# A change to a kernel

A Trainium2 kernel in raw Bass. Each change is traced through the code before it is run; then its result is given, and at the end why.

## The inputs

From the reference program:

~~~python
D_MODEL = 1024
BATCH = 1
SEQ = 256
DEPTH = 2
N_META = 16
DEEPNORM_ALPHA = (2 * DEPTH) ** 0.25
DEEPNORM_BETA = (8 * DEPTH) ** -0.25
LN_EPS = 1e-5
RG_WIDTH = 1344
RG_BLOCKS = 8
RG_BLOCK_W = RG_WIDTH // RG_BLOCKS
RG_CONV_W = 4
RG_C = 8.0
GLA_HEADS = 4
GLA_DK = D_MODEL // 2 // GLA_HEADS
GLA_DV = D_MODEL // GLA_HEADS
GLA_QK = GLA_HEADS * GLA_DK
GLA_VD = GLA_HEADS * GLA_DV
GLA_RANK = 16
GLA_TAU = 16.0
GLA_CHUNK = 64
GLA_PAD = (-N_META) % GLA_CHUNK
D_FF = 3584
N_EXPERTS = 8
TOP_K = 2
N_REC = (DEPTH + 1) // 2
N_GLA = DEPTH // 2
DEPTH_2 = 1
CHUNK = 64
Q_BLOCK = 128
EPS = 1e-6
MLA_HEADS = 8
MLA_NOPE = 64
MLA_ROPE = 32
MLA_QK = MLA_NOPE + MLA_ROPE
MLA_V = 64
MLA_Q_LORA = 384
MLA_KV_LORA = 256
ROPE_THETA = 10000.0
DIFF_HEADS = 4
DIFF_HEAD_DIM = 64
DIFF_V = 2 * DIFF_HEAD_DIM
REL_BUCKETS = 32
REL_MAX_DIST = 128
MIX_WIDTH = MLA_HEADS * MLA_V + DIFF_HEADS * DIFF_V
IN_WIDTH = sum(IN_WIDTHS)
IN_SPLITS = np.cumsum(IN_WIDTHS)[:-1].tolist()
N_GROUPS = 4
def setup_inputs(seed=0):
    out = dict(first_inputs(seed))
    for name, value in second_inputs(seed + 1).items():
        if name != "x":
            out[name + "_2"] = value
    return out
def setup_inputs(seed=0):
    import zlib
    import numpy as np
    out = dict(_drawn_inputs(seed))
    spreads = {}
    factors = {'rg_b_gates': 8.0,
     'gla_b_gate': 3.771,
     'gla_norm_g': 8.0,
     'b_ada_2': 2.726,
     'norm1_g_2': 6.603,
     'mla_cq_g_2': 8.0,
     'mla_ckv_g_2': 8.0,
     'mla_q_g_2': 8.0,
     'mla_k_g_2': 8.0,
     'diff_q_g_2': 8.0,
     'diff_k_g_2': 8.0,
     'lambda_q1_2': 8.0,
     'lambda_k1_2': 7.549,
     'lambda_q2_2': 8.0,
     'lambda_k2_2': 5.703,
     'diff_subln_g_2': 4.345,
     'norm2_g_2': 2.77,
     'b_rg_2': 7.099,
     'b_re_2': 8.0}
    for name, (base, spread) in spreads.items():
        noise = np.random.default_rng([zlib.crc32(name.encode()), seed]).standard_normal(out[name].shape)
        drawn = base * np.exp(spread * noise) if base else spread * noise
        out[name] = __import__('jax').numpy.asarray(drawn.astype(out[name].dtype))
    for name, factor in factors.items():
        out[name] = (out[name] * factor).astype(out[name].dtype)
    return out
~~~

## The kernel

This version passes the check below. Parts that the changes do not touch are left out, as marked.

~~~python
from contextlib import ExitStack
import math
import numpy as np
import concourse.bass as bass
from concourse import mybir
F32 = mybir.dt.float32
F32R = mybir.dt.float32r
I32 = mybir.dt.int32
U32 = mybir.dt.uint32
ALU = mybir.AluOpType
ACT = mybir.ActivationFunctionType
AX = mybir.AxisListType
# ... lines 13 to 16 left out
CW = 2048
NRAW, NSPL = 4, 3
NRING, CAP = 13, 64
# ... lines 20 to 26 stand in the diff
         (8, 24), (12, 25), (16, 26), (23, 27), (32, 28), (46, 29), (64, 30), (91, 31)]
TILES = [(2, 16, 0), (0, 128, 16), (1, 128, 144)]
XTILES = [(0, 128, 16), (1, 128, 144)]
QTILES = [(0, 128, 0), (1, 128, 128)]
C_ID, C_CM, C_SM, C_AM, C_IF, C_UP, C_IO, C_END = 0, 128, 256, 528, 912, 928, 1056, 1312
# ... lines 32 to 49 left out
    def up(self, *keys, by=1):
        self.n += by
        for key in keys:
            self.value[key] = self.n
        return by
    def label(self, key):
        self.value[key] = self.n
    def at(self, *key):
        return 1 if Sig.counting else self.value[key]
# ... lines 59 to 64 left out
    def take(self, e, *key):
        while self.back[self.turn] is None:
            self.turn = (self.turn + 1) % 8
        i = self.turn
        self.turn = (i + 1) % 8
        for sig, *mark in self.back[i]:
            e.wait_ge(sig.s, sig.at(*mark))
        self.back[i] = None
        assert not Sig.counting or key not in self.of, key
        self.of[key] = i
        return self.ps[i]
    def give(self, key, *backs):
        self.back[self.of[key]] = backs
# ... lines 78 to 89 left out
    def __init__(self, raw, hi, lo, pe, name=""):
        self.raw, self.hi, self.lo, self.pe, self.name = raw, hi, lo, pe, name
        self.chunks, self.split, self.index, self.stop, self.kept = [], [], {}, None, set()
    def add(self, key, rows, n, pieces, split=True, zero=False, keep=False):
        i = len(self.chunks)
        if keep:
            self.kept.add(i)
        if split:
            self.split.append(i)
        self.index[key] = i
        self.chunks.append((key, rows, n, pieces, len(self.split) - 1 if split else None, zero))
# ... lines 101 to 103 left out
def build(nc, d, out):
    ctx = ExitStack()
    sem = lambda name: ctx.enter_context(nc.semaphore(name))
    sb = lambda name, shape, dt=F32: ctx.enter_context(nc.sbuf_tensor(name, shape, dt))
    pe, act, dve, pool = (Sig(sem(f"s_{n}_done")) for n in ("pe", "act", "dve", "pool"))
    bank = Banks([ctx.enter_context(nc.psum_tensor(f"ps{i}", [128, 512], F32)) for i in range(8)])
    landed = {n: Sig(sem(f"s_{n}_in")) for n in (
        "ident", "x", "vec", "row", "cst", "ln0", "ln1", "ln2", "ln3", "rw1", "rw2", "wgu", "bgr", "ngb", "pos0", "pos1",
        "posr", "relb", "small", "br", "out")}
    M = Stream([Sig(sem(f"s_raw{i}_in")) for i in range(NRAW)], Sig(sem("s_hi")), Sig(sem("s_lo")), pe)
    cst = sb("cst", [128, C_END])
    with ExitStack() as own:
        right = lambda name, shape, dt=F32: own.enter_context(nc.sbuf_tensor(name, shape, dt, side="right"))
        xh = right("xh", [128, 8, T], F32R)
        xl = right("xl", [128, 8, T], F32R)
        raw = right("raw", [128, NRAW, CW])
# ... lines 120 to 123 left out
    right = lambda name, shape, dt=F32: ctx.enter_context(nc.sbuf_tensor(name, shape, dt, side="right"))
# ... lines 125 to 140 left out
    colA = sb("colA", [128, 128])
    colB = sb("colB", [128, 18])
    modc = sb("modc", [128, 48])
    row1 = sb("row1", [128, 512])
    flags = sb("flags", [128, 2], I32)
    idn = cst[:, C_ID:C_ID + 128]
    def by_rows(w, o, m, n):
        return lambda s: [(s.rearrange("p (k n) -> p k n", k=m), w[:, o:o + n].rearrange("(k p) n -> p k n", p=128))]
# ... lines 149 to 151 left out
    wgt, w_ada = d["rg_w_gates"][0], d["w_ada_2"][0]
    n_ada = iter(range(24))
# ... lines 154 to 161 stand in the diff
            a, b = wgt[:, 2 * j].rearrange("g c n -> c g n"), wgt[:, 2 * j + 1].rearrange("g c n -> c g n")
# ... lines 163 to 165 left out
    for j in range(6):
        M.add(("xr", j), 128, 8 * 224, by_rows(w_rg, 1344 + 224 * j, 8, 224))
    for j in range(4):
# ... lines 169 to 197 stand in the diff
        return [("u", 0)] + [y for e_ in range(ne) for y in [("u", e_ + 1)] * (e_ + 1 < ne) + [("d", e_)]]
    def plan_first(S, key):
        w_in, w_out = d["moe_w_in"][0], d["moe_w_out"][0]
        def chunk(x, u, nm, gi, j):
            if nm == "d":
                part = lambda v: w_out[bass.ds(v, 1), 256 * j:256 * j + 256, :].rearrange("e (p k) n -> p (e k) n", p=128)
                m = 2
            else:
                o, n = GROUPS[gi]
                o, m = o + (3584 if nm == "u" else 0), 1
                part = lambda v: w_in[bass.ds(v, 1), 128 * j:128 * j + 128, o:o + n].rearrange("e (k p) n -> p (e k) n", p=128)
# ... lines 209 to 255 left out
    main.pe, main.act, main.dve, main.S, main.bank = pe, act, dve, R1, bank
    second = Main()
    second.pe, second.act, second.dve, second.S, second.bank = pe, act, dve, R2, bank
    ROUNDS1, ROUNDS2 = ("m1b", "m1c", "m1d"), ("m2b", "m2c", "m2d")
    again1, again2 = Again("m1", NRING1, plan_first, ROUNDS1), Again("m2", NRING, plan_pairs, ROUNDS2)
    at = [0]
# ... lines 262 to 266 left out
# ... lines 267 to 273 stand in the diff
# ... lines 274 to 366 left out
    def weights(e, S, key):
        i = S.index[key]
        _, rows, n, _, s, _ = S.chunks[i]
        if s is None:
            e.wait_ge(S.raw[i % NRAW].s, S.raw[i % NRAW].at(i))
            return raw[0:rows, i % NRAW, 0:n]
        e.wait_ge(S.lo.s, S.lo.at(s))
        return whi[0:rows, s % NSPL, 0:n], wlo[0:rows, s % NSPL, 0:n]
    def used(S, key):
        return ("used", S.index[key])
    def split_hi(e, S, s):
# ... lines 378 to 382 left out
        if s >= NSPL:
            e.wait_ge(S.pe.s, S.pe.at("used", S.split[s - NSPL]))
        e.activation(whi[0:rows, s % NSPL, 0:n], raw[0:rows, i % NRAW, 0:n], ACT.Copy).then_inc(S.hi.s, S.hi.up((s,)))
# ... lines 386 to 389 left out
        ins = e.tensor_tensor(wlo[:, s % NSPL, a], raw[:, i % NRAW, a], whi[:, s % NSPL, a].bitcast(F32), ALU.subtract)
# ... lines 391 to 394 left out
    def split_lo(e, S, s):
# ... lines 396 to 398 left out
        _, rows, n, _, _, _ = S.chunks[i]
        e.wait_ge(S.hi.s, S.hi.at(s))
        e.tensor_tensor(wlo[0:rows, s % NSPL, 0:n], raw[0:rows, i % NRAW, 0:n], whi[0:rows, s % NSPL, 0:n].bitcast(F32),
                        ALU.subtract).then_inc(S.lo.s, S.lo.up((s,)))
    def load_chunks(e, S, begin, end):
        for i in range(begin, end):
            _, rows, n, pieces, s, zero = S.chunks[i]
            k = i % NRAW
            if first <= i < first + NRAW:
# ... lines 408 to 414 stand in the diff
            if zero:
                e.wait_ge(pool.s, pool.at("zero", i))
            slot = raw[0:rows, k, 0:n]
            for dst, src in pieces(slot):
                e.dma_start(dst, src).then_inc(S.raw[k].s, S.raw[k].up((i,), by=16))
# ... lines 420 to 426 left out
    def act_turn(e, key, tiles, nk, hi, gain=None, begin=0):
        c0, c1 = min(c for _, _, c in tiles), max(c + n for _, n, c in tiles)
        for k in range(begin, nk):
            p, o = bank(key, k)[:, c0:c1], hi[:, k, c0:c1]
            e.wait_ge(pe.s, pe.at(key, "T", k))
            if gain is not None and gain(k) is not None:
                e.activation(o, p, ACT.Copy, scale=gain(k)).then_inc(act.s, act.up((key, "hi", k)))
            else:
                e.activation(o, p, ACT.Copy).then_inc(act.s, act.up((key, "hi", k)))
    def dve_turn(e, key, tiles, nk, hi, lo, gain=None, begin=0):
# ... lines 437 to 477 left out
    def dve_rsqrt(e, y, x, tmp, *keys):
# ... lines 479 to 489 left out
# ... lines 490 to 528 stand in the diff
        for a, (x, start, stop) in enumerate(parts):
# ... lines 530 to 533 left out
    def pe_last_two(e, key, acc, front, wkeys, x, meta, tiles=XTILES):
        w = [[a.rearrange("p (i n) -> p i n", i=2) for a in weights(e, M, k)] for k in wkeys]
# ... lines 536 to 540 left out
        for t, n, cc in tiles:
# ... lines 542 to 546 left out
            ins.then_inc(pe.s, pe.up((key, "tile", t), *(used(M, k) for k in wkeys)))
# ... lines 548 to 580 left out
    def act_ln_tiles(e, key, first, between):
        e.wait_ge(dve.s, dve.at(key, "stat", 0))
        for t, n, _ in first:
            c = place[t]
            e.activation(h[0:n, t, :], h[0:n, t, :], ACT.Identity, bias=rs[0:n, 0, c:c + 1], scale=rs[0:n, 1, c:c + 1]).then_inc(
                act.s, act.up((key, "norm", 0)))
        between()
        e.wait_ge(dve.s, dve.at(key, "stat", 1))
        e.activation(h[:, 1, 0:512], h[:, 1, 0:512], ACT.Identity, bias=rs[:, 0, 2:3], scale=rs[:, 1, 2:3]).then_inc(
            act.s, act.up((key, "norm", 1)))
# ... lines 591 to 602 left out
    def pe_turn_tiles(e, key, norm, tiles, nk, ahead, back=None):
# ... lines 604 to 678 left out
    def pe_spin_apart(e, key, n, width=512):
# ... lines 680 to 682 left out
    def pe_setup(e):
        e.wait_ge(landed["ident"].s, landed["ident"].at("all"))
        pe_spin_apart(e, "x0", 14, 128)
        e.wait_ge(landed["x"].s, landed["x"].at("all"))
        pe_turn(e, "x0", src_h, TILES, 8)
    def pe_vectors(e):
        e.wait_ge(landed["vec"].s, landed["vec"].at("all"))
# ... lines 690 to 695 left out
        e.wait_ge(landed["row"].s, landed["row"].at("all"))
        e.transpose(p[:, 0:128], rowA, idn)
        e.transpose(p[:, 128:146], rowB, cst[0:18, C_ID:C_ID + 18]).then_inc(pe.s, pe.up(("col",)))
        bank.give(("col",), (dve, "col"))
    def act_setup(e):
        act_turn(e, "x0", TILES, 5, xh)
        e.wait_ge(M.raw[0].s, M.raw[0].at(0))
        for key, a in XR0:
            e.activation(whi[:, 0, a], raw[:, 0, a], ACT.Copy).then_inc(M.hi.s, M.hi.up(key))
# ... lines 705 to 708 left out
        e.activation(sp[:, 0, :], lam, ACT.Abs).then_inc(act.s, act.up())
# ... lines 710 to 719 stand in the diff
            e.tensor_tensor(wlo[:, 0, a], raw[:, 0, a], whi[:, 0, a].bitcast(F32), ALU.subtract).then_inc(M.lo.s, M.lo.up(key))
# ... lines 721 to 726 left out
        e.tensor_copy(colA[:, :], bank("col")[:, 0:128]).then_inc(dve.s, dve.up())
# ... lines 728 to 730 left out
    def pe_rg_in(e, key, back):
        for j in range(6):
# ... lines 733 to 737 left out
            for i in range(2):
# ... lines 739 to 747 left out
                ins.then_inc(pe.s, pe.up((key, m), used(M, (key, j))) if i else pe.up((key, m)))
# ... lines 749 to 751 left out
    def pe_rg(e):
        pe_rg_in(e, "xr", "conv")
        for j in range(4):
            wh, wl = (w.rearrange("p (g k n) -> p g k n", g=2, k=3) for w in weights(e, M, ("gt", j)))
            e.wait_ge(dve.s, dve.at("xc", 3 * j + 2))
            for mt in range(3):
                for g in range(2):
# ... lines 759 to 763 left out
# ... lines 764 to 771 stand in the diff
            wh, wl = (w.rearrange("p (i n) -> p i n", i=2) for w in weights(e, M, ("ro", j)))
            for i in range(2):
                m = 2 * j + i
                e.wait_ge(dve.s, dve.at("y", m))
                for t, n, cc in XTILES:
# ... lines 777 to 780 left out
            ins.then_inc(pe.s, pe.up(used(M, ("ro", j))))
# ... lines 782 to 787 left out
    def act_rg(e):
        s = NSPL
        def behind(m):
            e.wait_ge(dve.s, dve.at("conv", m))
            e.activation(xch[:, m, :], X2[:, m, :], ACT.Copy).then_inc(act.s, act.up(("xc", m)))
# ... lines 793 to 964 left out
    def router_load(e, sig, *srcs):
        o = 0
        for s, m in srcs:
            e.dma_start(rwr[:, :, o:o + m], s.rearrange("(k p) n -> p k n", p=128)).then_inc(sig.s, sig.up(("all",), by=16))
# ... lines 969 to 972 left out
    def pe_ffn(e):
        e.wait_ge(landed["cst"].s, landed["cst"].at("all"))
        for j in range(14):
            for nm in "gu":
                wh, wl = (w.rearrange("p (k n) -> p k n", k=8) for w in weights(e, M, ("ffn", nm, j)))
                for i in range(2):
                    p = bank.take(e, "f" + nm, 2 * j + i)[:, 0:T]
                    for k in range(8):
                        if j == 0 and nm == "g" and i == 0:
                            e.wait_ge(dve.s, dve.at("x1", "lo", k))
                        ins = mm3(e, p, wh[:, k, 128 * i:128 * i + 128], wl[:, k, 128 * i:128 * i + 128], xh[:, k, :], xl[:, k, :],
# ... lines 984 to 998 stand in the diff
            wh, wl = (w.rearrange("p (i n) -> p i n", i=2) for w in weights(e, M, ("ffn", "d", j)))
            for i in range(2):
                f = 2 * j + i
                e.wait_ge(dve.s, dve.at("fa", f))
                for t, n, cc in XTILES:
                    for q in range(2):
                        mm3(e, acc[t, q][0:n, :], fah[:, f, cc:cc + n], fal[:, f, cc:cc + n],
# ... lines 1006 to 1011 stand in the diff
# ... lines 1012 to 1014 left out
    def act_ffn(e, s):
        e.wait_ge(pe.s, pe.at("end_rg"))
        e.wait_ge(dve.s, dve.at("end_rg"))
        for j in range(14):
# ... lines 1019 to 1021 left out
            for f in (2 * j, 2 * j + 1):
                g = fsg[:, f % 4, :]
                e.wait_ge(pe.s, pe.at("fg", f))
# ... lines 1025 to 1035 stand in the diff
        s += 1
# ... lines 1037 to 1039 left out
    def dve_ffn(e, s):
        e.wait_ge(pe.s, pe.at("end_rg"))
        e.wait_ge(act.s, act.at("end_rg"))
        for j in range(14):
# ... lines 1044 to 1053 left out
                e.tensor_copy(fam[:, f, :], g[:, 0:32]).then_inc(dve.s, dve.up(("fa", f)))
# ... lines 1055 to 1063 stand in the diff
        split_lo(e, M, s)
# ... lines 1065 to 1071 left out
    def pool_gla(e):
        e.wait_ge(pe.s, pe.at("ln1", "tile", 1))
        e.dma_start(bgr[:, :], d["gla_b_gate"][0].rearrange("(a n) -> a n", a=4)).then_inc(landed["bgr"].s, landed["bgr"].up(("all",), by=16))
# ... lines 1075 to 1077 left out
        e.dma_start(wgu, d["gla_w_gate_up"][0]).then_inc(landed["wgu"].s, landed["wgu"].up(("all",), by=16))
# ... lines 1079 to 1081 left out
    def pe_chan(e, key, j, first=None):
# ... lines 1083 to 1090 left out
    def pe_tokm(e, key, j, tiles, n, tx=None):
        wh, wl = (w.rearrange("p (k n) -> p k n", k=8) for w in weights(e, M, (key, j)))
        for t, nt, cc in tiles:
# ... lines 1094 to 1098 left out
            ins.then_inc(pe.s, pe.up((key, j, t), used(M, (key, j))))
            bank.give((key, j, t), (act, key, j, t))
    def pe_rows_out(e, key, acc, tiles, tx, chunks):
        for j in range(chunks):
# ... lines 1103 to 1110 left out
            ins.then_inc(pe.s, pe.up((key,), used(M, (key, j))))
    def pe_gla(e):
        wh, wl = (w.rearrange("p (k n) -> p k n", k=8) for w in weights(e, M, ("gz", 0)))
        p = bank.take(e, "gz")[0:16, 0:T]
        for k in range(8):
            e.wait_ge(dve.s, dve.at("x2", "lo", k))
# ... lines 1117 to 1124 stand in the diff
        bank.give(("bg",), (dve, "bgT"))
        e.wait_ge(act.s, act.at("zT"))
        e.wait_ge(landed["wgu"].s, landed["wgu"].at("all"))
        for hh in range(4):
            p = bank.take(e, "lg", hh)
            e.matmul(p[:, 0:T], wgu[:, 128 * hh:128 * hh + 128], zT[:, :], start=True, stop=True).then_inc(pe.s, pe.up(("lg", hh)))
# ... lines 1131 to 1146 stand in the diff
            for hh in range(4):
                ins = e.transpose(p[0:n, 128 * hh:128 * hh + 128], E4[:, hh, cc:cc + n], idn)
# ... lines 1149 to 1151 left out
        for t, n, cc in XTILES:
# ... lines 1153 to 1155 left out
            ins.then_inc(pe.s, pe.up(("sc", t)))
# ... lines 1157 to 1164 stand in the diff
            t, p0, n = ((2, 0, 16), (0, 0, 64), (0, 64, 64), (1, 0, 64))[ch]
# ... lines 1166 to 1172 left out
        for t, n, cc in XTILES:
            e.wait_ge(dve.s, dve.at("S", 2 * t + 1, 1))
            for pr in range(2):
                p = bank.take(e, "o", t, pr)
                for hh in (2 * pr, 2 * pr + 1):
# ... lines 1178 to 1181 left out
                                       Sst[:, 2 * t + u, 256 * hh:256 * hh + 256], start=False, stop=True)
# ... lines 1183 to 1190 stand in the diff
                p[k] = bank.take(e, "x3", k)
            return e.transpose(p[k][:, XTILES[t][2]:XTILES[t][2] + 128], on[:, t, 128 * k:128 * k + 128], idn)
# ... lines 1193 to 1196 left out
        for k in range(8):
# ... lines 1198 to 1200 left out
# ... lines 1201 to 1218 stand in the diff
# ... lines 1219 to 1228 left out
        e.activation(fl(E3), fl(bb), ACT.Exp, scale=1.0 / 16).then_inc(act.s, act.up(("E3",)))
# ... lines 1230 to 1236 stand in the diff
                    e.wait_ge(pe.s, pe.at("ko", t))
                    e.activation(kot[0:n, t, :], bank("ko", t)[0:n, :], ACT.Copy).then_inc(act.s, act.up(("ko", t)))
                for t, n, _ in tiles:
                    if t == tiles[-1][0] and (key, j) != ("gr", 2):
                        split_hi(e, M, s)
# ... lines 1242 to 1247 stand in the diff
            e.wait_ge(pe.s, pe.at("gr", 3, t))
            e.activation(rt[0:n, t, 768:1024], bank("gr", 3, t)[0:n, 0:256], ACT.Silu).then_inc(act.s, act.up(("gr", 3, t)))
        split_hi(e, M, s)
        s += 1
# ... lines 1252 to 1258 stand in the diff
    def dve_gla(e, s):
# ... lines 1260 to 1275 left out
        for hh in range(4):
            e.tensor_tensor_scan(bb[:, hh, :], cst[:, C_SM:C_SM + T], lg[:, hh, :], 0.0, ALU.mult, ALU.add).then_inc(dve.s, dve.up())
# ... lines 1278 to 1291 left out
        for j in range(2):
            for m in (2 * j, 2 * j + 1):
# ... lines 1294 to 1298 left out
# ... lines 1299 to 1305 stand in the diff
# ... lines 1306 to 1314 left out
        dve_ln_finish(e, "ln1", 1, XTILES)
        e.wait_ge(dve.s, dve.at("zero"))
        for t, n, cc in XTILES:
            e.wait_ge(pe.s, pe.at("sc", t))
# ... lines 1319 to 1326 stand in the diff
# ... lines 1327 to 1333 left out
                        e.tensor_copy(o, a).then_inc(dve.s, dve.up(("S", ch, pr)))
# ... lines 1335 to 1337 left out
        e.wait_ge(act.s, act.at("gr", 2, 1))
        e.wait_ge(landed["ngb"].s, landed["ngb"].at("all"))
# ... lines 1340 to 1343 left out
        for t in range(2):
# ... lines 1345 to 1359 left out
            e.wait_ge(act.s, act.at("gr", 3, t))
# ... lines 1361 to 1363 left out
        dve_turn(e, "x3", XTILES, 8, xh, xl)
        for _ in range(2):
# ... lines 1366 to 1372 stand in the diff
# ... lines 1373 to 1381 left out
        up = cst[:, C_UP:C_UP + 128]
        e.matmul(p[:, 0:ne], up, masks[:, 0, 0:ne], start=True, stop=True)
        e.matmul(p[:, 16:16 + ne], up, masks[:, 1, 0:ne], start=True, stop=False)
        ins = e.matmul(p[:, 16:16 + ne], one[:, :], masks[:, 0, 0:ne], start=False, stop=True)
# ... lines 1386 to 1402 left out
    def ring_slots(nm, last, more, end):
        split = [i for i in range(last - NRAW, last) if M.chunks[i][4] is not None]
# ... lines 1405 to 1424 left out
        for i, ((key, x, _, _, _, u), _, _, pieces, _, _) in enumerate(C.S.chunks):
# ... lines 1426 to 1450 left out
        key, rank, back, number, many = (srt[:, i, :] for i in range(5))
# ... lines 1452 to 1491 left out
    def pe_first(e, C, key, w, extra=None):
# ... lines 1493 to 1513 left out
        def part(x, i):
# ... lines 1515 to 1653 left out
    def act_first(e, C, key, w, extra=None):
# ... lines 1655 to 1664 left out
        def part(x, i):
# ... lines 1666 to 1683 left out
        def up(x):
            step = 0
            for gi, (o, n) in enumerate(GROUPS):
                for nm in "gu":
                    for j in range(8):
                        step += 1
                        if x + 1 < NP1 and step == 10:
                            choose_sel(x + 1)
                        if x + 1 < NP1 and 11 <= step < 15:
                            part(x + 1, step - 11)
                        if gi and nm == "g" and j == 0:
                            turn(x, gi - 1)
                        if extra is not None:
                            extra(e, x, step)
                    if nm == "g":
                        e.wait_ge(C.pe.s, C.pe.at(key, "g", x, gi))
                        for b in range(n // 512):
                            if gi or x:
                                y_, g_ = (x, gi - 1) if gi else (x - 1, 1)
                                e.wait_ge(C.pe.s, C.pe.at(key, "turno", y_, g_))
                            e.activation(w["sgm"][:, b, :], bk(key, "g", x, gi, b)[:, :], ACT.Silu).then_inc(
                                C.act.s, C.act.up((key, "silu", x, gi, b)))
                        e.activation(w["sgo"][:, 0:n // 4], bk(key, "go", x, gi)[:, 0:n // 4], ACT.Silu).then_inc(
                            C.act.s, C.act.up((key, "siluo", x, gi)))
# ... lines 1708 to 1724 left out
    def dve_first(e, C, key, w, r, extra=None, between=None):
# ... lines 1726 to 1747 left out
        def up(x):
            step = 0
            for gi, (o, n) in enumerate(GROUPS):
                for nm in "gu":
                    for j in range(8):
                        step += 1
                        if step == 2 and x:
                            gather_out(x - 1)
                        if extra is not None:
                            extra(e, x, step)
                e.wait_ge(C.pe.s, C.pe.at(key, "u", x, gi))
                for b in range(n // 512):
                    g = w["sgm"][:, b, :]
                    e.wait_ge(C.act.s, C.act.at(key, "silu", x, gi, b))
                    e.tensor_tensor(g, g, bk(key, "u", x, gi, b)[:, :], ALU.mult).then_inc(C.dve.s, C.dve.up((key, "mul", x, gi, b)))
                g = w["sgo"][:, 0:n // 4]
                e.wait_ge(C.act.s, C.act.at(key, "siluo", x, gi))
                e.tensor_tensor(g, g, bk(key, "uo", x, gi)[:, 0:n // 4], ALU.mult).then_inc(C.dve.s, C.dve.up((key, "mulo", x, gi)))
            choose(x + 2)
# ... lines 1767 to 1788 left out
        for r, key in enumerate(ROUNDS1):
# ... lines 1790 to 1809 left out
    def load_flag(engine, n, key, when=None):
# ... lines 1811 to 1832 left out
    def act_moe_copy(e, key, hh, src, ts=(0, 1)):
# ... lines 1834 to 1890 left out
# ... lines 1891 to 1901 stand in the diff
        act_router(e, "m1", 8)
# ... lines 1903 to 1909 stand in the diff
# ... lines 1910 to 1913 left out
        e.tensor_scalar(far[:, :], cst[:, C_IO:C_IO + 128], 256.0, None, ALU.add).then_inc(dve.s, dve.up())
        dve_ln_finish(e, "ln2", 2, XTILES[:1])
# ... lines 1916 to 1921 left out
    def dve_route1_end(e):
        dve_ln_finish(e, "ln2", 2, XTILES[1:])
        dve_top2_share(e, "m1")
# ... lines 1925 to 1931 stand in the diff
            e.wait_ge(s.s, s.at("end_gla"))
        e.wait_ge(dve.s, dve.at("ln2", "full"))
        for t in range(2):
            sig = landed[f"pos{t}"]
            e.dma_start(pi[:, t:t + 1], d["positions_2"][0, 128 * t:128 * t + 128].rearrange("(p a) -> p a", a=1)).then_inc(
                sig.s, sig.up(("all",), by=16))
        e.dma_start(pkb, bcast("positions_2")).then_inc(landed["posr"].s, landed["posr"].up(("all",), by=16))
        e.dma_start(rb[:, :], d["rel_bias_2"].rearrange("(a b) h -> a (b h)", a=1).partition_broadcast(128)).then_inc(
            landed["relb"].s, landed["relb"].up(("all",), by=16))
    def dve_rel(e, x, step):
        if (x, step) != (0, 2):
            return
        for nm in ("pos0", "pos1", "posr", "relb"):
            e.wait_ge(landed[nm].s, landed[nm].at("all"))
# ... lines 1946 to 1984 left out
    def pe_pairs(e, C, key, w, extra=None):
# ... lines 1986 to 1999 left out
        def part(x, q):
# ... lines 2001 to 2027 left out
        def up(x, before):
            e.wait_ge(C.act.s, C.act.at(key, "part", x, 1))
            u = 128 * (x % 2)
            step = 0
            for nm in "gu":
                p = bk.take(e, key, nm, x)
                for kh in range(2):
                    both = pair_weights(e, C, SLOTS, (key, x, nm, kh), 4)
                    for k in range(4):
                        kk_ = 4 * kh + k
                        for v in range(2):
                            ins = e.matmul(p[64 * v:64 * v + 64, :], xg[:, kk_, u + 64 * v:u + 64 * v + 64], both[v][:, k, :],
                                           start=kk_ == 0, stop=kk_ == 7)
                    ins.then_inc(C.pe.s, C.pe.up(*pair_used(C, (key, x, nm, kh)), (key, nm, x)))
                    step += 1
                    if step == 1 and x + 1 < NP:
                        choose_sel(x + 1)
                    if step == 2 and before >= 0:
                        scatter(before)
                    if step in (2, 3) and x + 1 < NP:
                        part(x + 1, step - 2)
                    if extra is not None:
                        extra(e, x, step)
                bk.give((key, nm, x), (C.act, key, "silu", x) if nm == "g" else (C.dve, key, "mul", x))
# ... lines 2052 to 2081 left out
    def act_pairs(e, C, key, w, extra=None):
# ... lines 2083 to 2091 left out
        def part(x, q):
# ... lines 2093 to 2105 left out
        def up(x):
            for step in range(1, 5):
                if step == 1 and x + 1 < NP:
                    choose_sel(x + 1)
                if step == 2:
                    e.wait_ge(C.pe.s, C.pe.at(key, "g", x))
                    if x >= 2:
                        e.wait_ge(C.pe.s, C.pe.at(key, "turn", x - 2))
                    e.activation(w["sg"][:, x % 2, :], bk(key, "g", x)[:, :], ACT.Silu).then_inc(C.act.s, C.act.up((key, "silu", x)))
                if step in (2, 3) and x + 1 < NP:
                    part(x + 1, step - 2)
                if extra is not None:
                    extra(e, x, step)
# ... lines 2119 to 2139 left out
    def dve_pairs(e, C, key, w, r, extra=None):
# ... lines 2141 to 2151 left out
        def up(x):
            for step in range(1, 5):
                if step == 4:
                    g = w["sg"][:, x % 2, :]
                    e.wait_ge(C.act.s, C.act.at(key, "silu", x))
                    e.wait_ge(C.pe.s, C.pe.at(key, "u", x))
                    e.tensor_tensor(g, g, bk(key, "u", x)[:, :], ALU.mult).then_inc(C.dve.s, C.dve.up((key, "mul", x)))
                if extra is not None:
                    extra(e, x, step)
            choose(x + 2)
# ... lines 2162 to 2191 left out
        for r, key in enumerate(ROUNDS2):
# ... lines 2193 to 2282 left out
    def act_tokm(e, key, j, tiles, s, dst, f=ACT.Copy):
# ... lines 2284 to 2459 left out
    def pe_mid(e):
# ... lines 2461 to 2513 left out
        for j in range(2):
# ... lines 2515 to 2522 left out
            ins.then_inc(pe.s, pe.up(used(M, ("wo", j))))
# ... lines 2524 to 2543 left out
            bank.give(("x7", k), by_turns("x7", k))
# ... lines 2545 to 2551 stand in the diff
# ... lines 2552 to 2698 left out
    def dve_mid(e):
# ... lines 2700 to 2711 left out
        e.wait_ge(landed["ln3"].s, landed["ln3"].at("all"))
# ... lines 2713 to 2715 left out
        for t in range(2):
# ... lines 2717 to 2723 stand in the diff
# ... lines 2724 to 2908 left out
        M.stop = first_split
# ... lines 2910 to 2920 left out
        M.stop = len(M.split)
# ... lines 2922 to 2927 left out
        M.stop = first_split
# ... lines 2929 to 2939 left out
        M.stop = len(M.split)
# ... lines 2941 to 3010 left out
~~~

## The check

Each version is built for the chip and then run in the instruction-level simulator with its race detector on. The run must end, and the outputs must be finite and agree with the reference within bounds. A version can fail by a data race, a semaphore race, a deadlock, NaN or inf, wrong values, a read of memory that it has not written, or a refusal by the build. The simulator fills memory that was never written with NaN and refuses most reads of bytes that still belong to an earlier tile. The race detector takes semaphore waits and drains, with what follows from them, as order. Queue order serves between TensorE's matmuls and transposes, except in the row-tile case below; on another engine it does not order a compute instruction's write after an earlier compute instruction's read, whatever the distance. It also counts as data races, when nothing orders them, two engines on one PSUM bank and 32-partition quadrant, reads included; two matmuls from different row tiles of one tiling mode into one bank and quadrant; and two Pool instructions in which different Q7 cores both read or both write the same 16 partitions, the cores being counted from each operand's start partition. A wait on an engine's compute instruction covers its earlier compute instructions. Most reads of SBUF or PSUM bytes last written under another tensor's name are refused, padding included.

## Change 1, to the kernel above

~~~diff
--- before.py
+++ after.py
@@ -20,7 +20,8 @@
 NRING1, NMORE1, CAP_A, CAP_B = 11, 1, 96, 64
 NP1 = 4
 GROUPS = [(0, 2048), (2048, 1536)]
-FFN_ADA = (4, 6, 8, 10)
+DOWN_ADA = (0, 2, 4, 6, 8, 10)
+GLA_ADA = (("gv", 2), ("gv", 3), ("gr", 0), ("gr", 1), ("gr", 2))
 LAMBDA_INIT = 0.8 - 0.6 * math.exp(-0.3 * 0)
 STEPS = [(-90, 14), (-63, 13), (-45, 12), (-31, 11), (-22, 10), (-15, 9), (-11, 8), (-7, 7), (-6, 6), (-5, 5),
          (-4, 4), (-3, 3), (-2, 2), (-1, 1), (0, 0), (1, 17), (2, 18), (3, 19), (4, 20), (5, 21), (6, 22), (7, 23),
@@ -154,8 +155,7 @@
     def plan_ada(n):
         for _ in range(n):
             j = next(n_ada)
-            part = w_ada[256 * (j % 4):256 * (j % 4) + 256, 1024 * (j // 4):1024 * (j // 4) + 1024]
-            M.add(("ada", j), 128, CW, by_rows(part, 0, 2, 1024), split=False)
+            M.add(("ada", j), 128, CW, by_rows(w_ada, 256 * j, 8, 256), split=False)
     def gate_pieces(j):
         def pieces(s):
             v = s.rearrange("p (g k n) -> p g k n", g=2, k=3)
@@ -169,29 +169,27 @@
         M.add(("gt", j), 112, 2 * 3 * 336, gate_pieces(j), zero=True)
     for j in range(6):
         M.add(("gb", j), 128, 8 * 224, by_rows(w_rg, 224 * j, 8, 224))
-    plan_ada(2)
     for j in range(6):
         M.add(("ro", j), 112, CW, by_blocks(w_ro, j, 112), keep=True)
     for j in range(14):
         M.add(("ffn", "g", j), 128, CW, by_rows(d["ffn_w_in"][0], 256 * j, 8, 256))
         M.add(("ffn", "u", j), 128, CW, by_rows(d["ffn_w_in"][0], 3584 + 256 * j, 8, 256))
-        plan_ada(2 if j == 0 else 1 if j in FFN_ADA else 0)
-    plan_ada(2)
+        plan_ada(1 if j else 0)
     for j in range(14):
         M.add(("ffn", "d", j), 128, CW, by_blocks(d["ffn_w_out"][0], j, 128), keep=True)
+        plan_ada(1 if j - 1 in DOWN_ADA else 0)
     M.add(("gz", 0), 128, 128, by_rows(w_gl, 3072, 8, 16))
     for j in range(2):
         M.add(("gk", j), 128, CW, by_rows(w_gl, 512 + 256 * j, 8, 256))
-        plan_ada(2)
     for j in range(2):
         M.add(("gq", j), 128, CW, by_rows(w_gl, 256 * j, 8, 256))
-    plan_ada(2)
     for nm, o in (("gv", 1024), ("gr", 2048)):
         for j in range(4):
             M.add((nm, j), 128, CW, by_rows(w_gl, o + 256 * j, 8, 256))
+            plan_ada(1 if (nm, j) in GLA_ADA else 0)
     for j in range(4):
         M.add(("go", j), 128, CW, by_blocks(d["gla_w_out"][0], j, 128))
-    plan_ada(8)
+    assert next(n_ada, None) is None
     def moe_order(ne, F):
         if F > 512:
             return [(x, e_) for e_ in range(ne) for x in "ud"]
@@ -267,7 +265,7 @@
     def ph(name, shape, dt=F32):
         return phase_ctx[0].enter_context(nc.sbuf_tensor(f"{name}_{at[0]}", shape, dt))
     early = ExitStack()
-    silp = early.enter_context(nc.sbuf_tensor("silp", [128, 8, 32], F32))
+    ada1 = early.enter_context(nc.sbuf_tensor("ada1", [128, 512], F32))
     vT = ph("vT", [112, 12, 8])
     sp = ph("sp", [112, 6, 12])
     X1 = ph("X1", [112, 12, 275])
@@ -408,7 +406,9 @@
                 e.wait_ge(pe.s, pe.at("ring", R1.name, last_in(ring[:, 2 * NSPL + k, :])))
             if i >= NRAW:
                 p = S.chunks[i - NRAW][4]
-                if p is None or i - NRAW in S.kept:
+                if S.chunks[i - NRAW][0][0] == "ada":
+                    e.wait_ge(dve.s, dve.at(*S.chunks[i - NRAW][0]))
+                elif p is None or i - NRAW in S.kept:
                     e.wait_ge(S.pe.s, S.pe.at("used", i - NRAW))
                 else:
                     e.wait_ge(S.lo.s, S.lo.at(p))
@@ -490,39 +490,39 @@
         for key in keys:
             dve.label(key)
     silc = colA[:, 120:128]
-    ada_row = [row1[:, 0:256], row1[:, 256:512]]
-    quarters = idn.rearrange("p (c r) -> p c r", r=32)[:, :, 0]
-    def pe_ada(e, j):
-        g, r = j // 4, j % 4
-        w = weights(e, M, ("ada", j)).rearrange("p (k n) -> p k n", k=2)
-        p = bank("ada", g) if r else bank.take(e, "ada", g)
+    ada_acc = [[a[:, 0:256], a[:, 256:512]] for a in (row1, ada1)]
+    def dve_ada_sum(e, j):
+        i = M.index["ada", j]
+        w = raw[:, i % NRAW, :].rearrange("p (k n) -> p k n", k=8)
         if j == 0:
             e.wait_ge(act.s, act.at("silc"))
-        for k in range(2):
-            for c in range(4):
-                ins = e.matmul(p[32 * c:32 * c + 32, 0:256], silp[:, 2 * r + k, :], w[:, k, 256 * c:256 * c + 256],
-                               start=r == 0 and k == 0, stop=r == 3 and k == 1)
-        ins.then_inc(pe.s, pe.up(("ada", g), used(M, ("ada", j))))
+        if j >= 2:
+            e.wait_ge(pe.s, pe.at("adac", j - 2))
+        e.wait_ge(M.raw[i % NRAW].s, M.raw[i % NRAW].at(i))
+        for k in range(8):
+            o = ada_acc[j % 2][k % 2]
+            if k < 2:
+                e.tensor_scalar(o, w[:, k, :], silc[:, k:k + 1], None, ALU.mult).then_inc(dve.s, dve.up())
+            else:
+                e.wait_ge(dve.s, dve.n - 1)
+                e.scalar_tensor_tensor(o, w[:, k, :], silc[:, k:k + 1], o, ALU.mult, ALU.add).then_inc(dve.s, dve.up(("ada", j)))
+    def pe_ada_sum(e, j):
+        g, r = j // 4, j % 4
+        p = bank("adac", g) if r else bank.take(e, "adac", g)
+        e.wait_ge(dve.s, dve.at("ada", j))
+        for i in range(2):
+            for a in range(2):
+                ins = e.matmul(p[:, 2 * r + i:2 * r + i + 1], ada_acc[j % 2][a][:, 128 * i:128 * i + 128],
+                               cst[:, C_SM + 1:C_SM + 2], start=a == 0, stop=a == 1)
+        ins.then_inc(pe.s, pe.up(("adac", j)))
         if r == 3:
-            bank.give(("ada", g), (act, "ada_row", g))
+            bank.give(("adac", g), (act, "ada_col", g))
     def act_ada(e, g):
-        e.wait_ge(pe.s, pe.at("ada", g))
-        if g >= 2:
-            e.wait_ge(pe.s, pe.at("adac", g - 2))
-        e.activation(ada_row[g % 2], bank("ada", g)[:, 0:256], ACT.Copy).then_inc(act.s, act.up(("ada_row", g)))
-    def pe_ada_columns(e, g):
-        p = bank.take(e, "adac", g)
-        e.wait_ge(act.s, act.at("ada_row", g))
-        e.wait_ge(landed["ident"].s, landed["ident"].at("all"))
-        for i in range(2):
-            ins = e.matmul(p[:, 4 * i:4 * i + 4], ada_row[g % 2][:, 128 * i:128 * i + 128], quarters, start=True, stop=True)
-        ins.then_inc(pe.s, pe.up(("adac", g)))
-        bank.give(("adac", g), (dve, "ada_col", g))
-    def dve_ada(e, g):
-        e.wait_ge(pe.s, pe.at("adac", g))
-        by = lambda a: a.rearrange("p (c i) -> p i c", i=2)
-        e.tensor_tensor(by(modc[:, 8 * g:8 * g + 8]), bank("adac", g)[:, 0:8].rearrange("p (i c) -> p i c", i=2),
-                        by(colA[:, 64 + 8 * g:72 + 8 * g]), ALU.add).then_inc(dve.s, dve.up(("ada_col", g)))
+        e.wait_ge(pe.s, pe.at("adac", 4 * g + 3))
+        e.activation(modc[:, 8 * g:8 * g + 8], bank("adac", g)[:, 0:8], ACT.Copy).then_inc(act.s, act.up(("ada_col", g)))
+    def dve_ada(e):
+        e.wait_ge(act.s, act.at("ada_col", 5))
+        e.tensor_tensor(modc[:, :], modc[:, :], colA[:, 64:112], ALU.add).then_inc(dve.s, dve.up(("mod",)))
     def pe_meta_rows(e, p, key, parts):
         i = M.index[key]
         w = raw[0:M.chunks[i][1], i % NRAW, 0:CW].rearrange("p (i n) -> p i n", i=2)
@@ -710,10 +710,9 @@
         e.wait_ge(act.s, act.n)
         e.activation(sp[:, 0, :], sp[:, 0, :], ACT.Exp, scale=-1.0).then_inc(act.s, act.up(("elam",)))
         e.wait_ge(dve.s, dve.at("col"))
-        e.activation(silp[:, :, 0:1], silc.unsqueeze(2), ACT.Silu).then_inc(act.s, act.up(("silc",)))
+        e.activation(silc, silc, ACT.Silu).then_inc(act.s, act.up(("silc",)))
     def dve_setup(e):
         e.memset(rowB, 0.0).then_inc(dve.s, dve.up(("rowB",)))
-        e.memset(silp[:, :, :], 0.0).then_inc(dve.s, dve.up())
         dve_turn(e, "x0", TILES, 5, xh, xl)
         for key, a in XR0:
             e.wait_ge(M.hi.s, M.hi.at(*key))
@@ -764,8 +763,6 @@
                     ins.then_inc(pe.s, pe.up(("gt", 3 * j + mt, g), used(M, ("gt", j))))
                     bank.give(("gt", 3 * j + mt, g), (act, "gate", 3 * j + mt, g))
         pe_rg_in(e, "gb", "gelu")
-        for j in range(2):
-            pe_ada(e, j)
         acc = {(t, q): bank.take(e, "ln0", t, q) for t, _, _ in XTILES for q in range(2)}
         front = bank.take(e, "ln0", 2)
         for j in range(4):
@@ -984,15 +981,8 @@
                                   k == 0, k == 7)
                     ins.then_inc(pe.s, pe.up(("f" + nm, 2 * j + i), used(M, ("ffn", nm, j))) if i else pe.up(("f" + nm, 2 * j)))
                     bank.give(("f" + nm, 2 * j + i), (act, "fg", 2 * j + i) if nm == "g" else (dve, "fu", 2 * j + i))
-            if j == 0:
-                for i in (2, 3):
-                    pe_ada(e, i)
-            elif j in FFN_ADA:
-                pe_ada(e, 4 + FFN_ADA.index(j))
-            if j in (2, 12):
-                pe_ada_columns(e, j // 12)
-        for j in (8, 9):
-            pe_ada(e, j)
+                if j and nm == "g":
+                    pe_ada_sum(e, j - 1)
         acc = {(t, q): bank.take(e, "ln1", t, q) for t, _, _ in XTILES for q in range(2)}
         front = bank.take(e, "ln1", 2)
         for j in range(12):
@@ -1006,6 +996,8 @@
                                   wh[:, i, 512 * q:512 * q + 512], wl[:, i, 512 * q:512 * q + 512], f == 0, False)
             ins = pe_meta_rows(e, front, ("ffn", "d", j), [(fam[:, f, :], f == 0, False) for f in (2 * j, 2 * j + 1)])
             ins.then_inc(pe.s, pe.up(used(M, ("ffn", "d", j))))
+            if j in DOWN_ADA:
+                pe_ada_sum(e, 13 + DOWN_ADA.index(j))
         e.wait_ge(dve.s, dve.at("fa", 27))
         pe_last_two(e, "ln1", acc, front, [("ffn", "d", 12), ("ffn", "d", 13)],
                     lambda m, cc, n: (fah[:, 24 + m, cc:cc + n], fal[:, 24 + m, cc:cc + n]),
@@ -1025,11 +1017,13 @@
                 if f >= 4:
                     e.wait_ge(dve.s, dve.at("fa", f - 4))
                 e.activation(g, bank("fg", f)[:, 0:T], ACT.Silu).then_inc(act.s, act.up(("fg", f)))
+                if f in (8, 16, 24):
+                    act_ada(e, f // 8 - 1)
                 e.wait_ge(dve.s, dve.at("fu", f))
                 e.activation(fah[:, f, :], g, ACT.Copy).then_inc(act.s, act.up(("fa", f)))
-            if j in (0, 10):
-                act_ada(e, j // 10)
         for j in range(13):
+            if j == 6:
+                act_ada(e, 3)
             split_hi(e, M, s)
             s += 1
         act_ln_tiles(e, "ln1", TILES[:2], lambda: split_hi(e, M, s))
@@ -1055,9 +1049,11 @@
             if j == 0:
                 dve_ln_finish(e, "ln0", 0, TILES)
                 dve.label(("ln0", "full"))
-            if j in (3, 13):
-                dve_ada(e, j // 13)
+            if j < 13:
+                dve_ada_sum(e, j)
         for j in range(13):
+            if j in DOWN_ADA:
+                dve_ada_sum(e, 13 + DOWN_ADA.index(j))
             split_lo(e, M, s)
             s += 1
         dve_ln_tiles(e, "ln1", (TILES[:2], TILES[2:]))
@@ -1117,8 +1113,6 @@
             ins = mm3(e, p, wh[:, k, :], wl[:, k, :], xh[:, k, :], xl[:, k, :], k == 0, k == 7)
         ins.then_inc(pe.s, pe.up(("gz",), used(M, ("gz", 0))))
         bank.give(("gz",), (act, "zT"))
-        for j in (10, 11):
-            pe_ada(e, j)
         p = bank.take(e, "bg")
         e.wait_ge(landed["bgr"].s, landed["bgr"].at("all"))
         e.transpose(p[:, 0:4], bgr[:, :], cst[0:4, C_ID:C_ID + 4]).then_inc(pe.s, pe.up(("bg",)))
@@ -1131,16 +1125,10 @@
             bank.give(("lg", hh), (dve, "lg", hh))
         pe_chan(e, "gk", 0)
         pe_chan(e, "gk", 1)
-        for j in (12, 13):
-            pe_ada(e, j)
-        pe_ada_columns(e, 2)
         pe_chan(e, "gq", 0)
         pe_chan(e, "gq", 1)
-        for j in (14, 15):
-            pe_ada(e, j)
         for j in range(2):
             pe_tokm(e, "gv", j, TILES, 256)
-        pe_ada_columns(e, 3)
         e.wait_ge(dve.s, dve.at("gk", 3))
         for t, n, cc in TILES:
             p = bank.take(e, "ko", t)
@@ -1157,8 +1145,10 @@
             bank.give(("sc", t), (dve, "sc", t))
         for j in range(2, 4):
             pe_tokm(e, "gv", j, TILES, 256)
+            pe_ada_sum(e, 17 + j)
         for j in range(3):
             pe_tokm(e, "gr", j, XTILES, 256)
+            pe_ada_sum(e, 21 + j)
         e.wait_ge(act.s, act.at("gv", 3, 1))
         e.wait_ge(act.s, act.at("ko", 1))
         for ch in range(4):
@@ -1183,8 +1173,6 @@
                     ins.then_inc(pe.s, pe.up(("o", t, hh)))
                 bank.give(("o", t, pr), (dve, "on", t, pr))
         pe_tokm(e, "gr", 3, XTILES, 256)
-        for j in (16, 17):
-            pe_ada(e, j)
         p = {}
         def turn(k, t):
             if t == 0:
@@ -1201,18 +1189,13 @@
             bank.give(("x3", k), (dve, "x3", "lo", k))
         acc = {(t, q): bank.take(e, "ln2", t, q) for t, _, _ in XTILES for q in range(2)}
         pe_rows_out(e, "go", acc, XTILES, "x3", 2)
-        pe_ada(e, 18)
         pe_last_two(e, "ln2", acc, None, [("go", 2), ("go", 3)],
                     lambda m, cc, n: (xh[:, 4 + m, cc:cc + n], xl[:, 4 + m, cc:cc + n]), [])
-        for j in range(19, 23):
-            pe_ada(e, j)
-        pe_ada_columns(e, 4)
         pe_turn_tiles(e, "x4", "ln2", QTILES, 8, 6, by_turns)
         pe.label(("end_gla",))
     def act_gla(e, s):
         e.wait_ge(pe.s, pe.at("gz"))
         e.activation(zT[:, :], bank("gz")[0:16, 0:T], ACT.Copy).then_inc(act.s, act.up(("zT",)))
-        act_ada(e, 2)
         split_hi(e, M, s)
         s += 1
         e.wait_ge(dve.s, dve.at("E1"))
@@ -1230,7 +1213,6 @@
         for j in range(4):
             split_hi(e, M, s)
             s += 1
-        act_ada(e, 3)
         for key, tiles, dst, f in (("gv", TILES, vt, ACT.Copy), ("gr", XTILES, rt, ACT.Silu)):
             for j in range(4 if key == "gv" else 3):
                 for t, n, cc in TILES if (key, j) == ("gv", 2) else ():
@@ -1242,6 +1224,8 @@
                         s += 1
                     e.wait_ge(pe.s, pe.at(key, j, t))
                     e.activation(dst[0:n, t, 256 * j:256 * j + 256], bank(key, j, t)[0:n, 0:256], f).then_inc(act.s, act.up((key, j, t)))
+                if (key, j) in (("gv", 2), ("gr", 2)):
+                    act_ada(e, 4 if key == "gv" else 5)
         split_hi(e, M, s)
         s += 1
         for t, n, _ in XTILES:
@@ -1252,7 +1236,7 @@
         act_turn(e, "x3", XTILES, 8, xh)
         split_hi(e, M, s)
         s += 1
-        act_ln_tiles(e, "ln2", XTILES[:1], lambda: act_ada(e, 4))
+        act_ln_tiles(e, "ln2", XTILES[:1], lambda: None)
         act_router_turn(e, "x4", ln_gain(16), ln_shift(16))
         act.label(("end_gla",))
         return s
@@ -1299,7 +1283,6 @@
                 e.tensor_tensor(E4[:, m, :], p, E4[:, m, :], ALU.mult).then_inc(dve.s, dve.up(("gk", m)))
         split_lo(e, M, s)
         s += 1
-        dve_ada(e, 2)
         e.wait_ge(act.s, act.at("E3"))
         e.tensor_copy(decs, E3[:, :, 16:272].rearrange("p h (c s) -> p h c s", s=64)[:, :, :, 63]).then_inc(dve.s, dve.up(("decs",)))
         e.wait_ge(dve.s, dve.at("decs"))
@@ -1319,8 +1302,9 @@
             for hh in range(4):
                 e.copy_predicated(sc[:, t, 128 * hh:128 * hh + 128], cst[:, C_CM:C_CM + 128].bitcast(U32),
                                   bank("sc", t)[:, 128 * hh:128 * hh + 128]).then_inc(dve.s, dve.up(("sc", t)))
-        dve_ada(e, 3)
         for j in range(6):
+            if j < 5:
+                dve_ada_sum(e, 19 + j)
             split_lo(e, M, s)
             s += 1
         for ch in range(4):
@@ -1366,7 +1350,6 @@
             split_lo(e, M, s)
             s += 1
         dve_ln_tiles(e, "ln2", (XTILES[:1], XTILES[1:]))
-        dve_ada(e, 4)
         dve_router_turn(e, "x4", ln_gain(16), ln_shift(16))
         dve.label(("end_gla",))
         return s
@@ -1891,11 +1874,9 @@
     bcast = lambda nm: d[nm].partition_broadcast(128)
     def pe_route1(e):
         pe_router(e, "m1", 8, landed["rw1"], "x4")
-        pe_ada(e, 23)
         e.wait_ge(dve.s, dve.at("m1", "one"))
         e.wait_ge(dve.s, dve.at("m1", "masks"))
         pe_moe_ranks(e, main, w1["one"], 8)
-        pe_ada_columns(e, 5)
     def act_route1(e):
         e.wait_ge(pe.s, pe.at("end_gla"))
         e.wait_ge(dve.s, dve.at("end_gla"))
@@ -1903,7 +1884,6 @@
         act_top2(e, "m1")
         e.wait_ge(dve.s, dve.at("ln2", "full", 0))
         act_moe_copy(e, "m1", lambda t: w1["hh"][:, t, :], lambda t: h[:, t, :], (0,))
-        act_ada(e, 5)
         e.wait_ge(dve.s, dve.at("ln2", "full", 1))
         act_moe_copy(e, "m1", lambda t: w1["hh"][:, t, :], lambda t: h[:, t, :], (1,))
     def dve_route1(e):
@@ -1925,7 +1905,7 @@
         dve_top2_gates(e, "m1", 8)
         pick_out(e, of_place[:, 2], gates[:, :, 0:8], 2)
         dve.label(("gates", "of place"))
-        dve_ada(e, 5)
+        dve_ada(e)
         dve_over(e)
     def pool_route1(e):
         for s in (pe, act, dve):
@@ -2545,7 +2525,7 @@
         pe.label(("end_mid",))
     def act_mid(e):
         s = first_split
-        e.wait_ge(dve.s, dve.at("ada_col", 5))
+        e.wait_ge(dve.s, dve.at("mod"))
         act_diagonals(e, "g1", modc[:, 16:24])
         e.wait_ge(pool.s, pool.at("bias"))
         act_spread(e, "g1", g1t)
@@ -2717,7 +2697,7 @@
             e.wait_ge(dve.s, dve.at("ln3", "centred", t))
             e.scalar_tensor_tensor(h[:, t, :], h[:, t, :], rs[:, 1, t:t + 1], lnb, ALU.mult, ALU.add).then_inc(
                 dve.s, dve.up(("ln3", t)))
-        e.wait_ge(dve.s, dve.at("ada_col", 5))
+        e.wait_ge(dve.s, dve.at("mod"))
         e.scalar_tensor_tensor(gc[:, 0, :], modc[:, 8:16], 1.0, colA[:, 112:120], ALU.add, ALU.mult).then_inc(dve.s, dve.up())
         e.scalar_tensor_tensor(gc[:, 1, :], modc[:, 32:40], 1.0, colB[:, 0:8], ALU.add, ALU.mult).then_inc(dve.s, dve.up())
         split_half(e, M, s, 0)
~~~

### Trace

1. The diff, in order.
- Constants: `FFN_ADA` goes; `DOWN_ADA` has six entries and `GLA_ADA` five.
- `plan_ada`: a chunk becomes 8 row blocks by 256 columns, still `CW` = 2048 wide. The chunks move to new stream positions.
- `silp` (1 KiB per partition) becomes `ada1` (2 KiB).
- `load_chunks`: the slot of an ada chunk is freed by a DVE mark.
- New `dve_ada_sum`, `pe_ada_sum`, `act_ada`, `dve_ada`. They touch `raw`, `row1`, `ada1`, bank `adac`, `modc`.
- `act_setup`: Silu in place on `silc`. `dve_setup`: a memset goes.
- Calls move in rg, ffn, gla and route1; the waits in mid become `"mod"`.

2. Count of chunks. `plan_ada(1 if j else 0)` gives 13 (0 to 12), `DOWN_ADA` 6 (13 to 18), `GLA_ADA` 5 (19 to 23): 24, so the assertion holds. DVE sums j<13, then `13 + index`, then `19 + j` for j<5. PE sums `j - 1`, `13 + index`, 19 and 20 (`17 + j`), 21 to 23 (`21 + j`). Each number appears once per engine, in order.

3. Is the arithmetic the same? Row 128k+p lands at `w[:, k, :]` on partition p, and `silc[:, k]` holds that input. Even k go to accumulator half 0, odd k to half 1. The matmul sums over partitions: output column 256j+128i+m reaches partition m, bank column 2r+i, hence `modc` column 8g+2r+i. The old layout was 8g+2c+i with c the 256-column part: identical. Bias `colA[:, 64:112]` is the same slice in one piece.

4. Is `cst[:, C_SM + 1]` a column of ones? It is the multiplier of `tensor_tensor_scan`, zero only where a chunk starts. The chunks start at 0, 16, 80, 144, 208, as `XTILES` and the `16:272` slice of `decs` show. Position 1 must carry the sum, so it is 1. PE waits for `landed["cst"]` at the head of `pe_ffn`. Closed.

5. PSUM flags. Each of the eight columns is a closed pair: `start` at a=0, accumulate at a=1. By the Trainium skill's PSUM page a first matmul clears bits over the bank, not data, so finished columns survive a later `start`. No other pair is open in that bank, since it is held from r=0 to r=3.

6. DVE chain. For k=2, `wait_ge(dve.s, dve.n - 1)` covers k=0; for k=3 it covers k=1; k=7 covers k=5. That wait or an explicit drain is needed, as the race detector takes waits and drains, with what follows from them, as order. Both SBUF inputs start at partition 0. PE waits on `("ada", j)`, whose value is that of k=7.

7. Reuse of the accumulators. The write for j waits on `adac` j-2, the PE reader of the same buffer. For j=0, could `row1` still be read if `rowA` lies there (its definition is left out)? DVE waits `silc`, which waits DVE `col`, which copies the bank after the transposes. Closed on that path. `ada1` is written in full (256+256) before PE reads it. Its last reader is sum 23, earlier than the last reader of `silp`, so the close of `early` is not tightened.

8. Raw slots in ffn. Order: g0 u0 g1 u1 a0 g2 u2 a1 g3. With NRAW=4, a0 replaces g0, g3 replaces a0. Generally a_j takes u_j's slot, split before the end of DVE trip j; g_{j+2} takes a_{j-1}'s, summed in trip j-1. The split counts (three ahead) imply that trip j splits g_{j+1} and u_{j+1}; these need `used` u_{j-1} and g_j. PE reaches u_j after sum j-1, which DVE finished in trip j-1. No cycle.

9. Could the bank of `adac` 0 deadlock? Suspicion: act issues `act_ada(0)` at f=8, behind splits that need `used` u_3 and g_4; if a take that this point of act needs got that bank, PE and act would block. Let `adac` 0 be bank 0: fu2 1, fu3 2, fg4 3, fg5 4, fu4 5, fu5 6, fg6 7, fg7 1 (0 skipped), fu6 2, fu7 3, fg8 4, fg9 5. Sum 3 gives bank 0. fu8 6, fu9 7, fg10 0. So the first waiter is fg10, after u_4. The next cycles: `adac` 1 bank 2, first waited by fg18; `adac` 2 bank 4, by fg26. Act's f=16 and f=24 come earlier. Closed by the rotation.

10. Down phase. `adac` 3 is bank 6, accumulators 1 to 5, then sum 16 takes bank 6 after `ada_col` 3; act does that at its j=6, needing only sum 15 (PE j=4). a14 replaces d1, which is kept, so it waits PE `used`; DVE sums it at j=2 and PE has passed d1. a18 replaces d9 and is summed at DVE j=10, PE's d10. gk0 replaces a18. Six banks are held at most.

11. GLA. Order: gv2 a19 gv3 a20 gr0 a21 gr1 a22 gr2 a23 gr3. a21 replaces a19, a22 replaces a20, a23 replaces a21. DVE ada 21 waits sum 19 (after gv2), 22 waits 20, 23 waits 21 (after gr0). Act's `act_ada(4)` follows gv2 and `act_ada(5)` follows gr2; the latter needs DVE's j=4, which does not even need the split made by act at gr1. gv2's third tile reuses a ko bank, copied before it on act. No cycle.

12. `modc`. Act fills columns for g=0 to 5 at f=8, 16, 24, down j=6, gv 2, gr 2. DVE waits `ada_col` 5, which covers the earlier ones, then adds all 48. Both shown consumers wait `"mod"`. Act reads each bank after `adac` 4g+3, and the next taker waits for that read.

13. Slot release. `load_chunks` waits on the k=7 mark before overwriting; the raw semaphore's next DMA is therefore behind DVE's wait on it. The last four chunks are now go 0 to 3, all split; `ring_slots` sorts by that property, its remaining lines being left out. The total for the extra 1 KiB cannot be formed.

14. Weighing. Nothing printed leaves an access open. The riskiest new access is the PE read of `row1`/`ada1` against DVE's rewrite, closed by `pe.at("adac", j - 2)`; the riskiest order is bank reuse in ffn, closed by the count in step 9. Remaining doubt lies in space and `ring_slots`. The forecast is a pass.

Verdict before the run: it passes the check (chance of passing: 77 in 100).

### Result

The version passed the check. It also gave the right result on a Trainium2 chip.

## Why change 1 passed

A near version deadlocked:

~~~text
DeadlockException: Deadlock detected!
simulate(): machine quiescent with 42 timeline(s) still parked — deadlock:
  core 0 I-157: parked on SemWait { wait: SyncWait { sync_type: semaphore, id: 130, ant_name: Some("s_lo"), wait_mode: sem_ge_imm, wait_value: Some(37), wait_reg: None }, receive_overhead_ns: 0 }
  core 0 I-23677: parked on SemWait { wait: SyncWait { sync_type: semaphore, id: 102, ant_name: Some("s_dve_done"), wait_mode: sem_ge_imm, wait_value: Some(289), wait_reg: None }, receive_overhead_ns: 29 }
~~~

From that version to this one (the hunks that bear on the fault; 4 others are left out):

~~~diff
--- before.py
+++ after.py
@@ -507,6 +507,4 @@
                 e.wait_ge(dve.s, dve.n - 1)
                 e.scalar_tensor_tensor(o, w[:, k, :], silc[:, k:k + 1], o, ALU.mult, ALU.add).then_inc(dve.s, dve.up(("ada", j)))
-        if j % 4 == 1 and j > 4:
-            dve_ada(e, j // 4 - 1)
     def pe_ada_sum(e, j):
         g, r = j // 4, j % 4
@@ -519,9 +517,11 @@
         ins.then_inc(pe.s, pe.up(("adac", j)))
         if r == 3:
-            bank.give(("adac", g), (dve, "ada_col", g))
-    def dve_ada(e, g):
+            bank.give(("adac", g), (act, "ada_col", g))
+    def act_ada(e, g):
         e.wait_ge(pe.s, pe.at("adac", 4 * g + 3))
-        e.tensor_tensor(modc[:, 8 * g:8 * g + 8], bank("adac", g)[:, 0:8], colA[:, 64 + 8 * g:72 + 8 * g], ALU.add).then_inc(
-            dve.s, dve.up(("ada_col", g)))
+        e.activation(modc[:, 8 * g:8 * g + 8], bank("adac", g)[:, 0:8], ACT.Copy).then_inc(act.s, act.up(("ada_col", g)))
+    def dve_ada(e):
+        e.wait_ge(act.s, act.at("ada_col", 5))
+        e.tensor_tensor(modc[:, :], modc[:, :], colA[:, 64:112], ALU.add).then_inc(dve.s, dve.up(("mod",)))
     def pe_meta_rows(e, p, key, parts):
         i = M.index[key]
@@ -1018,7 +1018,11 @@
                     e.wait_ge(dve.s, dve.at("fa", f - 4))
                 e.activation(g, bank("fg", f)[:, 0:T], ACT.Silu).then_inc(act.s, act.up(("fg", f)))
+                if f in (8, 16, 24):
+                    act_ada(e, f // 8 - 1)
                 e.wait_ge(dve.s, dve.at("fu", f))
                 e.activation(fah[:, f, :], g, ACT.Copy).then_inc(act.s, act.up(("fa", f)))
         for j in range(13):
+            if j == 6:
+                act_ada(e, 3)
             split_hi(e, M, s)
             s += 1
~~~

The weakest place is the return of the `adac` bank to `bank.take` during the ffn. Once PE's sum 3 (trip j=4, after fg9) has closed group 0, the rotation offers that bank to fg10: the takes are fu8, fu9, then fg10. So whoever empties it must do so without needing fg10.

This version returns it with `(act, "ada_col", g)`, and act empties it at f=8, where `act_ada` waits only for sum 3. PE issues that sum before fg10.

The near version returned it with `(dve, "ada_col", g)`, through `if j % 4 == 1 and j > 4:` inside `dve_ada_sum`. The first such j is 5, at the end of DVE trip 5, after the work on f=10 and 11. That work needs PE's fg10 and fu10, and fg10 waited for the bank: a cycle. The wait on `adac` 3 in `dve_ada` was not the cause, since sum 5 already waits `j - 2`, which is 3.

The message fits: the wait on `s_dve_done` >= 289 is likely PE's take for fg10, and the one on `s_lo` >= 37 likely follows from the stalled DVE; the text names neither. The deciding rule comes from the code: `take` waits for the marks given.

The trace in hindsight. The forecast was right. Step 9 decided it: the rotation, recounted, gives fg10, fg18 and fg26 as first takers of the banks of groups 0, 1 and 2, and act empties them at f=8, 16 and 24. It asked the question that the near version fails on. Step 10's bank 6 for group 3 and step 11's slot replacements also recount correctly.

Step 8 ("three ahead") and step 11 ("the split made by act at gr1") rest on left-out lines, as does step 7 on `rowA`. The pass settles the space and `ring_slots` doubts of steps 13 and 14 for this build.

To carry over. When work that empties a PSUM bank moves to another engine or place in a rotating bank scheme, count which later take is offered that bank and check that the emptying instruction stands before anything that needs that take.
